# A change to a kernel

A Trainium2 kernel in raw Bass. Each change is traced through the code before it is run; then its result is given, and at the end why.

## The inputs

From the reference program:

~~~python
D_MODEL = 1024
BATCH = 1
SEQ = 512
DEPTH = 2
NSA_HEADS = 8
NSA_GROUPS = 2
NSA_HPG = NSA_HEADS // NSA_GROUPS
NSA_DK = 64
NSA_DV = 64
CMP_BLOCK = 32
CMP_STRIDE = 16
SLC_BLOCK = 64
N_SELECT = 16
WINDOW = 512
MLA_HEADS = 8
MLA_NOPE = 64
MLA_ROPE = 32
MLA_V = 64
MLA_Q_RANK = 384
MLA_KV_RANK = 256
ROPE_THETA = 10000.0
D_FF = 2816
N_MOD = 9
Q_BLOCK = 128
NORM_EPS = 1e-6
IN_SPLITS = (
    NSA_HEADS * NSA_DK,
    NSA_GROUPS * NSA_DK,
    NSA_GROUPS * NSA_DV,
    NSA_GROUPS * NSA_DK,
    NSA_GROUPS * NSA_DV,
    NSA_GROUPS * NSA_DK,
    NSA_GROUPS * NSA_DV,
    3 * NSA_HEADS,
    MLA_Q_RANK,
    MLA_KV_RANK,
    MLA_ROPE,
    2 * D_MODEL,
)
IN_TOTAL = sum(IN_SPLITS)
DEPTH_2 = 1
N_BRANCH = 4
BRANCH_WIDTH = 512
ML_HEADS = 4
ML_DK = 128
ML_DV = 128
FX_HEADS = 4
FX_DH = 128
LRU_WIDTH = 512
LRU_BLOCKS = 8
LRU_BLOCK = 64
CONV_WIDTH = 4
LRU_C = 8.0
GLA_HEADS = 4
GLA_DK = 64
GLA_DV = 128
GLA_RANK = 16
GLA_TAU = 16.0
D_FF_2 = 4 * D_MODEL
CHUNK = 64
def setup_inputs(seed=0):
    out = dict(first_inputs(seed))
    for name, value in second_inputs(seed + 1).items():
        if name != "x":
            out[name + "_2"] = value
    return out
def setup_inputs(seed=0):
    import zlib
    import numpy as np
    out = dict(_drawn_inputs(seed))
    spreads = {}
    factors = {'mla_q_norm': 8.0, 'mla_kv_norm': 3.878, 'fx_qnorm_g_2': 2.933, 'fx_knorm_g_2': 2.751}
    for name, (base, spread) in spreads.items():
        noise = np.random.default_rng([zlib.crc32(name.encode()), seed]).standard_normal(out[name].shape)
        drawn = base * np.exp(spread * noise) if base else spread * noise
        out[name] = __import__('jax').numpy.asarray(drawn.astype(out[name].dtype))
    for name, factor in factors.items():
        out[name] = (out[name] * factor).astype(out[name].dtype)
    return out
~~~

## The kernel

This version passes the check below. Parts that the changes do not touch are left out, as marked.

~~~python
S = 512
DM = 1024
FF1 = 22
FF2 = 32
NRAW = 5
NW = 3
AHEAD = 2
CHUNK_FF = 11
def chunks(n, step):
    return [(a, min(step, n - a)) for a in range(0, n, step)]
def plan():
    t, side = [], []
    def fm(name, nk, c):
        for k0, n in chunks(nk, 8):
            t.append((name, k0, n, c * 128, 128, True))
            if side:
                t.append(side.pop(0))
    def pair(n0, c0, n1, c1):
        t.append((n0, 0, 8, c0 * 128, 128, True))
        t.append((n1, 0, 8, c1 * 128, 128, True))
    def ffn(g, u, d, nf):
        for a, n in chunks(nf, CHUNK_FF):
# ... lines 23 to 39 left out
    def ada(l, groups):
        side.extend((f"ada{l}", 8 * g + k, 1, 0, 1024, False) for g in groups for k in range(8))
# ... lines 42 to 77 left out
    def tokens(name):
        for k0 in range(0, 8, 2):
            t.append((name, k0, 2, 0, 512, True))
    def gates(n):
        for m in range(8):
            fm("zg", 8, 8 * n + m)
    def merge(n):
        for m in range(8):
            fm(f"br{n}", 4, m)
# ... lines 87 to 112 left out
def columns():
    at, n = {}, 0
    for name, w in ([(f"{x}{l}", w) for l in range(2) for x, w in
                       (("bada", 72), ("qn", 3), ("kvn", 2), ("pek", 32), ("pev", 32))]
                    + [("fin", 8), ("n1", 8), ("n2", 8), ("bml", 13), ("bfx", 8), ("blru", 8), ("bgla", 8), ("bg", 32),
                       ("mlg", 4), ("fq", 1), ("fk", 1), ("cw", 16), ("cb", 4), ("lba", 4), ("lbx", 4), ("lam", 4),
                       ("gba", 2), ("glg", 4), ("half", 32),
                       ("ident", 128), ("ones", 128), ("sel", 512)]):
        at[name] = (n, w)
        n += w
    return at, n
def program(nc, A, OUT, stop=None):
# ... lines 125 to 128 left out
    ALU, ACT, AX = mybir.AluOpType, mybir.ActivationFunctionType, mybir.AxisListType
    MUL, ADD, SUB, MAX, MIN = ALU.mult, ALU.add, ALU.subtract, ALU.max, ALU.min
    V, SC, PO, TE = nc.vector, nc.scalar, nc.gpsimd, nc.tensor
    top = ExitStack()
    names = [0]
    def sem(name):
        return top.enter_context(nc.semaphore(name))
    class Queue:
        def __init__(self, name):
            self.sem, self.n, self.ops, self.seen = sem("s_" + name), 0, [], {}
        def __call__(self, waits, f, *args, inc=True, **named):
            need = {}
            for s, v in waits:
                if self.seen.get(s.name, 0) < v:
                    need[s.name] = (s, max(v, need.get(s.name, (s, 0))[1]))
            for k, (s, v) in need.items():
                self.seen[k] = v
            self.n += inc
            self.ops.append((list(need.values()), f, args, named, inc))
            return (self.sem, self.n)
        def last(self):
            return (self.sem, self.n)
        def run(self, eng):
            for waits, f, args, named, inc in self.ops:
                for s, v in waits:
                    eng.wait_ge(s, v)
                if f is not None:
                    i = f(*args, **named)
                    if inc:
                        i.then_inc(self.sem, 1)
        def dma(self, waits, s, dst, src):
            self(waits, lambda: nc.sync.dma_start(dst, src).then_inc(s, 16), inc=False)
    pe, act, dve, pool, sp = (Queue(x) for x in ("pe", "act", "dve", "pool", "sp"))
    def barrier():
        toks = [q.last() for q in (pe, act, dve, pool)]
        for q in (pe, act, dve, pool):
            q([t for t in toks if t[0] is not q.sem], None, inc=False)
    def sb(ctx, shape, dt=F32):
        names[0] += 1
        return ctx.enter_context(nc.sbuf_tensor(f"t{names[0]}", shape, dt))
    class Slot:
        def __init__(self, ap):
            self.ap, self.free, self.held = ap, [], False
        def done(self, *toks):
            self.free, self.held = list(toks), False
    class Ring:
        def __init__(self, slots):
            self.slots, self.i = slots, 0
        def take(self):
            s = self.slots[self.i % len(self.slots)]
            assert not s.held, "a buffer is taken before its release"
            self.i += 1
            s.held = True
            return s
        def next_held(self):
            return self.slots[self.i % len(self.slots)].held
    banks = [Slot(top.enter_context(nc.psum_tensor(f"ps{i}", [128, 512], F32))) for i in range(8)]
    B8 = Ring(banks)
# ... lines 187 to 189 left out
    raw = [sb(top, [128, 1024]) for _ in range(NRAW)]
# ... lines 191 to 195 left out
    tmp = Ring([Slot(sb(top, [128, 512])) for _ in range(4)])
    mod = sb(top, [128, 144])
    small = sb(top, [128, 96])
    def col(name, i=0, n=1):
        a, w = cols[name]
        assert i + n <= w
        return cst[:, a + i:a + i + n]
# ... lines 203 to 208 left out
    ntab = [0]
    def table(dst, src, *waits):
        sp.dma(waits, s_tab, dst, src)
        ntab[0] += 1
        return (s_tab, 16 * ntab[0])
# ... lines 214 to 217 left out
    IN = (s_in, 32)
# ... lines 219 to 222 left out
        def __init__(self):
            self.off, self.dma_n, self.split_n, self.next, self.released = 0, 0, 0, 0, set()
            self.rawfree = [[] for _ in range(NRAW)]
            self.wslots = Ring([Slot(i) for i in range(NW)])
            self.tiles = {}
        def load(self):
            i = self.dma_n
            name, k0, nk, c0, w, split = todo[i]
            n, s, off = nk * w, i % NRAW, self.off
            src = A["w"][off:off + 128 * n].rearrange("(p n) -> p n", p=128)
            sp.dma(self.rawfree[s], s_raw[s], raw[s][:, 0:n], src)
            self.off += 128 * n
            self.dma_n += 1
            t = Tile()
            t.i, t.n, t.w, t.raw, t.s = i, n, w, raw[s], s
            t.landed = (s_raw[s], 16 * (i // NRAW + 1))
            self.tiles[i] = t
        def release_raw(self, t, *toks):
            self.rawfree[t.s] = list(toks)
            self.released.add(t.i)
            while self.dma_n < len(todo) and self.dma_n - NRAW in self.released:
                self.load()
        def split(self):
            t = self.tiles[self.split_n]
            if todo[t.i][5]:
                w = self.wslots.take()
                t.slot, n = w, t.n
                h, lo = wh[w.ap], wl[w.ap]
                a = act([t.landed, *w.free], SC.activation, h[:, 0:n], t.raw[:, 0:n], ACT.Copy)
                t.tok = dve([a, t.landed, *w.free], V.tensor_tensor, lo[:, 0:n], t.raw[:, 0:n], h[:, 0:n].bitcast(F32), SUB)
                self.release_raw(t, t.tok)
            self.split_n += 1
        def get(self, name, k0, c0):
            i = self.next
            assert todo[i][0] == name and todo[i][1] == k0 and todo[i][3] == c0, (todo[i], name, k0, c0)
            self.next += 1
            while self.split_n <= i + AHEAD and self.split_n < self.dma_n:
                if self.split_n > i and todo[self.split_n][5] and self.wslots.next_held():
                    break
                self.split()
            t = self.tiles.pop(i)
            if todo[i][5]:
                w = t.w
                t.hi = lambda k: wh[t.slot.ap][:, k * w:(k + 1) * w]
                t.lo = lambda k: wl[t.slot.ap][:, k * w:(k + 1) * w]
            return t
        def done(self, t, tok):
            if todo[t.i][5]:
                t.slot.done(tok)
            else:
                self.release_raw(t, tok)
    st = Stream()
    for _ in range(NRAW):
        st.load()
    sp.dma([], s_in, x[:], A["x"].rearrange("(k p) s -> p k s", p=128))
    def mm(out, lhsT, rhs, start, stop, *waits, inc=False):
        return pe([*waits], TE.matmul, out, lhsT, rhs, start=start, stop=stop, inc=inc)
    class HL:
        def __init__(self, h, lo, n):
            self.h, self.l, self.tok = h, lo, [None] * n
    U = HL(uh, ul, 8)
    side = []
    def split_to(dst, k, src, *waits):
        a = act([*waits], SC.activation, dst.h[:, k, :], src, ACT.Copy)
        dst.tok[k] = dve([a, *waits], V.tensor_tensor, dst.l[:, k, :], src, dst.h[:, k, :].bitcast(F32), SUB)
        return dst.tok[k]
    def fm(bank, name, k0, nk, c, R, first=True, last=True, r0=None):
        r0 = k0 if r0 is None else r0
        k = 0
        for a, n in chunks(nk, 8):
            t = st.get(name, k0 + a, c * 128)
            for i in range(n):
                r = r0 + a + i
                s0, s1 = first and k == 0, last and k == nk - 1
                waits = [t.tok, R.tok[r]] + (bank.free if s0 else [])
                mm(bank.ap[:, :], t.hi(i), R.h[:, r, :], s0, False, *waits)
                mm(bank.ap[:, :], t.lo(i), R.h[:, r, :], False, False)
                tok = mm(bank.ap[:, :], t.hi(i), R.l[:, r, :], False, s1, inc=(i == n - 1))
                k += 1
            st.done(t, tok)
            if side:
                side.pop(0)()
        return tok
    def fm_steps(bank, name, c, R):
        t = st.get(name, 0, c * 128)
        for k in range(8):
            mm(bank.ap[:, :], t.hi(k), R.h[:, k, :], k == 0, False, t.tok, R.tok[k], *(bank.free if k == 0 else []))
            mm(bank.ap[:, :], t.lo(k), R.h[:, k, :], False, False)
            tok = mm(bank.ap[:, :], t.hi(k), R.l[:, k, :], False, k == 7, inc=(k == 7))
            if k == 7:
                st.done(t, tok)
            if k % 2:
                yield tok
    def fm_pair(b0, n0, c0, b1, n1, c1, R):
        ts = [st.get(n0, 0, c0 * 128), st.get(n1, 0, c1 * 128)]
        toks = [None, None]
        for k in range(8):
            for j, b in enumerate((b0, b1)):
                t = ts[j]
                mm(b.ap[:, :], t.hi(k), R.h[:, k, :], k == 0, False, t.tok, R.tok[k], *(b.free if k == 0 else []))
                mm(b.ap[:, :], t.lo(k), R.h[:, k, :], False, False)
                toks[j] = mm(b.ap[:, :], t.hi(k), R.l[:, k, :], False, k == 7, inc=(k == 7))
        for t, tok in zip(ts, toks):
            st.done(t, tok)
        return toks
# ... lines 328 to 343 left out
    def sumsq(ap, first, tok):
        if first:
            return pool([tok, *acc.free], PO.tensor_tensor, acc.ap[:], ap, ap, MUL)
        t = tmp.take()
        a = pool([tok, *t.free], PO.tensor_tensor, t.ap[:], ap, ap, MUL)
        b = pool([a], PO.tensor_tensor, acc.ap[:], acc.ap[:], t.ap[:], ADD)
        t.done(b)
        return b
# ... lines 352 to 367 left out
    def rstd_row(i, tok):
        dg = tmp.take()
        for b in range(4):
            a = dve([tok, *dg.free], V.tensor_scalar, dg.ap[:, 128 * b:128 * b + 128], ident, small[:, 32 + 4 * i + b:33 + 4 * i + b], None, MUL)
        bk = B8.take()
        bk.tok = mm(bk.ap[:, :], ones, dg.ap[:], True, True, a, *bk.free, inc=True)
        dg.done(bk.tok)
        return bk
    def apply(src, n, r, dst, scale, shift=None):
        free = pe.last()
        rest = []
# ... lines 379 to 391 left out
        return dst.tok[n - 1]
    def norm(src, n, parts, div, dst, scale, shift=None):
        t, used = rstd_cols([parts], [div], 1e-6)
        acc.done(used)
        for s in tail:
            s.done(used)
        tail.clear()
        return apply(src, n, rstd_row(0, t), dst, scale, shift)
# ... lines 400 to 402 left out
        def add(g, k):
            o = 72 * l + 8 * g
            t = st.get(f"ada{l}", 8 * g + k, 0)
            tok = dve([t.landed, tc], V.tensor_tensor_reduce, t.raw[:], t.raw[:], crow[:], 1.0, 0.0, MUL, ADD, mod[:, o + k:o + k + 1])
            st.done(t, tok)
            if k < 7:
                return
            tok = dve([tok, IN], V.tensor_tensor, mod[:, o:o + 8], mod[:, o:o + 8], col(f"bada{l}", 8 * g, 8), ADD)
            if g % 3 == 1:
                tok = dve([tok], V.tensor_scalar, mod[:, o:o + 8], mod[:, o:o + 8], 1.0, None, ADD)
            if g in (2, 8):
                tok = dve([tok], V.tensor_scalar, mod[:, o:o + 8], mod[:, o:o + 8], 0.5, None, MUL)
        return [lambda g=g, k=k: add(g, k) for g in groups for k in range(8)]
    def update(bank, tok, m, gate, sq, more=None):
# ... lines 417 to 444 left out
    def ffn(g, u, d, nf, gate, sq, extra=None, more=None):
        with ExitStack() as c:
# ... lines 447 to 449 left out
            H = HL(sb(c, [128, CHUNK_FF, 512], F32R), sb(c, [128, CHUNK_FF, 512], F32R), CHUNK_FF)
# ... lines 451 to 490 left out
    def attend(units, c, pt=None, spare=None, p=()):
        SB_, TB_, OB_ = Ring(banks[0:3]), Ring(banks[3:5] if spare else banks[3:6]), Ring(banks[5:7] if spare else banks[6:8])
        P = Ring([Slot(a) for a in p] + [Slot(sb(c, [128, 512])) for _ in range(4 - len(p))])
        PT = Ring([Slot(a) for a in pt or [sb(c, [128, 512]) for _ in range(3)]])
# ... lines 495 to 497 left out
        def s0(u):
            bk = SB_.take()
            L = u["L"]
            u["bk"], u["tq"] = bk, mm(bk.ap[:, 0:L], u["q"], u["k"], True, True, *u["waits"], *bk.free, inc=True)
        def s0b(u):
            bk, L, t = u["bk"], u["L"], u["tq"]
            bias, tb, slot = u["bias"]()
            p, s = P.take(), st4.take()
            u["p"], u["s"] = p, s
            a = dve([t, tb, *p.free, *s.free], V.tensor_tensor_reduce, p.ap[:, 0:L], bk.ap[:, 0:L], bias, 1.0, 3.0e38, ADD, MIN, s.ap[:, 0:1])
            bk.done(a)
            if slot is not None:
                slot.done(a)
            u["te"] = act([a], SC.activation, p.ap[:, 0:L], p.ap[:, 0:L], ACT.Exp, bias=s.ap[:, 0:1], scale=-1.0, accum_out=s.ap[:, 1:2])
# ... lines 512 to 558 left out
    SLOPE = [2.0 ** -(h + 1) for h in range(8)]
    def mla_nsa(l, oA, oB, toA, toB, c):
        with ExitStack() as c1:
# ... lines 562 to 625 left out
            with ExitStack() as c2:
                ckv, rope = oB[:, 0:2, :], oB[:, 2:4, :]
                cq, acc2 = mq[:, 4:7, :], mk[:, 7, :]
                Q = HL(sb(c2, [128, 3, 512], F32R), sb(c2, [128, 3, 512], F32R), 3)
                C = HL(sb(c2, [128, 2, 512], F32R), sb(c2, [128, 2, 512], F32R), 2)
# ... lines 631 to 713 left out
                def turn(dst, bank, t, j):
                    t0, t1 = tmp.take(), tmp.take()
                    a = dve([t, trope, *t0.free], V.tensor_tensor, t0.ap[64:96, :], bank.ap[64:96, :], rope[64:96, j, :], MUL)
                    b = dve([t, trope, *t1.free], V.tensor_tensor, t1.ap[64:96, :], bank.ap[96:128, :], rope[96:128, j, :], MUL)
                    o = pool([a, b, free], PO.tensor_tensor, dst, t0.ap[64:96, :], t1.ap[64:96, :], ADD)
                    t0.done(o)
                    t1.done(o)
                    return b, o
# ... lines 722 to 749 left out
            with ExitStack() as c2:
# ... lines 751 to 754 left out
                state = {}
                def bias_of(h, i, first, last):
                    def f():
                        if first:
                            s = bh.take()
                            state[h] = (s, dve([td, *s.free], V.tensor_scalar, s.ap[:], dist[:], -SLOPE[h], None, MUL))
                        s, t = state[h]
                        return s.ap[:, 384 - 128 * i:512], t, s if last else None
                    return f
                def close(o, tok, j):
                    def f(bk, t):
                        tok[j] = act([t], SC.activation, o[:, j, :], bk[:], ACT.Copy)
                        return tok[j]
                    return f
                for hh in range(4):
                    for i in range(4):
                        for br in range(2):
                            for g in range(2):
                                h = 4 * g + hh
                                units.append(dict(
                                    L=128 * i + 128, q=q[:, hh, 128 * i:128 * i + 128],
# ... lines 776 to 783 left out
                for j in range(4):
                    for i in range(4):
                        for h in (2 * j, 2 * j + 1):
                            p0 = 64 * (h % 2)
                            units.append(dict(
                                L=128 * i + 128, q=mq[0:96, h, 128 * i:128 * i + 128], k=mk[0:96, h, 0:128 * i + 128],
                                waits=[*tmq, *tmk, tmv], bias=lambda i=i: (mask[:, 384 - 128 * i:512], tmask, None), gate=None,
                                open=h % 2 == 0 and i == 0, first=True, end=True, pre=None,
                                out=lambda bk, p0=p0, i=i: bk[p0:p0 + 64, 128 * i:128 * i + 128],
# ... lines 793 to 796 left out
    def mix(l, gate):
        with ExitStack() as c:
# ... lines 799 to 801 left out
            OA = HL(sb(c, [128, 4, 512], F32R), sb(c, [128, 4, 512], F32R), 4)
            OB = HL(sb(c, [128, 4, 512], F32R), sb(c, [128, 4, 512], F32R), 4)
# ... lines 804 to 807 left out
            Y = HL(Yh, Yl, 8)
            for m in range(8):
# ... lines 810 to 824 left out
                s1.done(a)
                s0.done(split_to(Y, m, s0.ap[:], a))
            for m in range(8):
                b = B8.take()
                tok = fm(b, f"wo{l}", 0, 8, m, Y)
                tok = update(b, tok, m, gate, True)
            barrier()
        return tok
    def tokens(c, name, i):
        v = sb(c, [128, 4, 512])
        bt = tmp.take()
        tb = table(bt.ap[:], A["btok"][:, 512 * i:512 * i + 512], *bt.free)
        bs = tm(name, 8, 512, U, 2)
        for b in range(4):
            a = dve([bs[b].tok, tb], V.tensor_tensor, v[:, b, :], bs[b].ap[:], bt.ap[:], ADD)
            bs[b].done(a)
        bt.done(a)
        return v, a
    def feature(dst, name, i, bias, func=ACT.Identity, scale=1.0):
        b = B8.take()
        t = fm(b, name, 0, 8, i, U)
        a = act([t], SC.activation, dst, b.ap[:], func, bias=bias, scale=scale)
        b.done(a)
        return a
    def log_sigmoid(c, src, tok):
        t = sb(c, [128, 512])
        a = act([tok], SC.activation, t[:], src, ACT.Abs)
        a = act([a], SC.activation, t[:], t[:], ACT.Exp, scale=-1.0)
        a = act([a], SC.activation, t[:], t[:], ACT.Ln, bias=1.0)
        return dve([a, tok], V.scalar_tensor_tensor, t[:], src, 0.0, t[:], MIN, SUB), t
    class Gates:
        def __init__(self, n, sg, bgh, free):
            self.n, self.sg, self.bgh, self.free = n, sg, bgh, list(free)
            self.tok, self.m, self.tile, self.later = [None] * 8, 0, None, []
        def step(self, bank):
            if self.tile is None:
# ... lines 861 to 871 left out
        def settle(self):
            for i, b, t in self.later:
                a = act([t, *self.free], SC.activation, self.sg[:, i, :], b.ap[:], ACT.Tanh,
                        bias=self.bgh[:, 8 * self.n + i:8 * self.n + i + 1], scale=0.5)
                b.done(a)
                self.tok[i] = dve([a], V.tensor_scalar, self.sg[:, i, :], self.sg[:, i, :], 0.5, 0.5, MUL, ADD)
            self.later.clear()
        def __call__(self, n=1):
            for _ in range(n):
                self.settle()
                if self.m < 8:
                    self.step(lambda: banks[7])
        def run(self, n):
            for _ in range(n):
                if self.m < 8:
                    self.step(lambda: B8.take() if banks[7].held else banks[7])
        def flush(self):
            self.settle()
            while self.m < 8:
                self.run(4)
                self.settle()
    def merge(n, Y, merged, sg, g, tm_, out=None):
        g.flush()
        gone = pe.last()
        for m in range(8):
            b = B8.take()
            t = fm(b, f"br{n}", 0, 4, m, Y)
            if n == 0:
                a = dve([t, g.tok[m]], V.tensor_tensor, merged[:, m, :], sg[:, m, :], b.ap[:], MUL)
                b.done(a)
            else:
                a = dve([t, g.tok[m]], V.tensor_tensor, sg[:, m, :], sg[:, m, :], b.ap[:], MUL)
                b.done(a)
                a = dve([a, tm_[m]], V.tensor_tensor, merged[:, m, :], merged[:, m, :], sg[:, m, :], ADD)
            tm_[m] = a
            if out is not None:
                split_to(out, m, merged[:, m, :], a, gone)
    def head_norm(hs, toks, sq, gain, gate, Y, fill):
        ts = [pool([toks[h]], PO.tensor_tensor, sq[:, h, :], hs[:, h, :], hs[:, h, :], MUL) for h in range(4)]
        free = pe.last()
        fill.settle()
        fill.run(6)
        t, _ = rstd_cols([[(sq[:, h, :], ts[h])] for h in range(4)], [128], 1e-6)
        fill.run(2)
        rows = [rstd_row(h, t) for h in range(4)]
        fill.settle()
        fill.run(8)
        rest = []
        for h in range(5):
            if h < 4:
                r = rows[h]
                a = dve([r.tok], V.tensor_tensor, hs[:, h, :], hs[:, h, :], r.ap[:], MUL)
                r.done(a)
                a = dve([a], V.scalar_tensor_tensor, hs[:, h, :], hs[:, h, :], gain(h), gate[:, h, :], MUL, MUL)
                rest.append(act([a, free], SC.activation, Y.h[:, h, :], hs[:, h, :], ACT.Copy))
            if h > 0:
                Y.tok[h - 1] = dve([rest[h - 1], free], V.tensor_tensor, Y.l[:, h - 1, :], hs[:, h - 1, :], Y.h[:, h - 1, :].bitcast(F32), SUB)
    def second():
        B8.slots = banks[0:7]
        with ExitStack() as c:
            merged = sb(c, [128, 8, 512])
            Y = HL(sb(c, [128, 4, 512], F32R), sb(c, [128, 4, 512], F32R), 4)
            sg = sb(c, [128, 8, 512])
            tmg = [None] * 8
            bgh = sb(c, [128, 32])
            ffx = sb(c, [128, 512])
            rows = sb(c, [128, 512])
            nrm = dve([IN], V.tensor_scalar, bgh[:], col("bg", 0, 32), 0.5, None, MUL)
            act([nrm], None, inc=False)
            with ExitStack() as d:
                qk = sb(d, [128, 8, 512])
                mo = sb(d, [128, 4, 512])
                ai = sb(d, [4, 512])
# ... lines 945 to 949 left out
                for i in range(2):
                    b = (b0, b1)[i]
                    tqk = act([t01[i]], SC.activation, qk[:, i, :], b.ap[:], ACT.Identity, bias=col("bml", i))
                    b.done(tqk)
                for i in range(2, 8):
                    tqk = feature(qk[:, i, :], "zml", i, col("bml", i))
                b = B8.take()
                t = fm(b, "zml", 0, 8, 8, U)
                tr = act([t], SC.activation, rows[:], b.ap[:], ACT.Identity, bias=col("bml", 8))
                ti = act([t], SC.activation, ai[:], b.ap[64:68, :], ACT.Identity, bias=cst[64:68, cols["bml"][0] + 8:cols["bml"][0] + 9])
                b.done(ti)
                with ExitStack() as e:
                    tl, lf = log_sigmoid(e, rows[:], tr)
                    tF = dve([tl], V.tensor_tensor_scan, ffx[:], lf[:], lf[:], 0.0, ADD, ALU.bypass)
                for i in range(4):
                    bk = B8.take()
                    t = fm(bk, "zml", 0, 8, 9 + i, U)
                    a = dve([t], V.tensor_scalar, mo[:, i, :], bk.ap[:], col("bml", 9 + i), None, ADD)
                    bk.done(a)
                    a = act([a], SC.activation, mo[:, i, :], mo[:, i, :], ACT.Tanh, scale=0.5)
                    tmo = dve([a], V.tensor_scalar, mo[:, i, :], mo[:, i, :], 0.5, 0.5, MUL, ADD)
                v, tv = tokens(d, "zmlT", 0)
                fill = Gates(0, sg, bgh, [])
                a = dve([tF, ti], V.tensor_tensor, ai[:], ai[:], ffx[0:4, :], SUB)
                tm_ = dve([a], V.tensor_tensor_scan, mx[:], ai[:], ai[:], 0.0, MAX, MAX)
                tf = dve([tm_], V.tensor_tensor, fmx[:], mx[:], ffx[0:4, :], ADD)
                b = B8.take()
                for j in range(4):
                    t = pe([a, *b.free], TE.transpose, b.ap[:, 4 * j:4 * j + 4], ai[:, 128 * j:128 * j + 128], ident[0:4, 0:4])
                tac = dve([t], V.tensor_copy, acol[:].rearrange("p j h -> p (j h)"), b.ap[:, 0:16])
                b.done(tac)
                hs, hv = qk[:, 0:4, :], [None] * 4
                E = Ring([Slot(sb(d, [128, 512])) for _ in range(4)])
                for h in range(4):
# ... lines 984 to 986 left out
                    teb = mm(eb.ap[:], sel, fmx[:], True, True, tf, *eb.free, inc=True)
                    d0, d1 = tmp.take(), tmp.take()
                    te = act([teb, *d0.free], SC.activation, d0.ap[:], eb.ap[:], ACT.Exp, scale=-1.0)
                    eb.done(te)
# ... lines 991 to 1023 left out
            with ExitStack() as d:
# ... lines 1025 to 1064 left out
                for h in range(4):
                    for i in range(4):
                        def bias(h=h, i=i):
                            s, L = bh.take(), 128 * i + 128
                            a = dve([tfb, tfc, *s.free], V.tensor_scalar, s.ap[:, 0:L], fb[:, h, 0:L], fcol[:, i, h:h + 1], None, SUB)
                            a = dve([a, tmk], V.tensor_tensor, s.ap[:, L - 128:L], s.ap[:, L - 128:L], mask[:, 384:512], ADD)
                            return s.ap[:, 0:L], a, s
                        def close(bk, t, h=h):
                            return split_to(Y, h, bk[:], t, pe.last())
                        units.append(dict(
                            L=128 * i + 128, q=qk[:, h, 128 * i:128 * i + 128], k=qk[:, 4 + h, 0:128 * i + 128],
                            waits=[tqk, tv], bias=bias, gate=None, open=i == 0, first=True, end=True, pre=None,
                            out=lambda bk, i=i: bk[:, 128 * i:128 * i + 128],
                            v=lambda b, h=h: v[:, b, 128 * h:128 * h + 128], close=close if i == 3 else None))
                attend(units, d, [sq[:, 5 + i, :] for i in range(3)], fill, [ffx])
                ms.done(dve.last())
                fill.flush()
                barrier()
            merge(1, Y, merged, sg, fill, tmg)
            with ExitStack() as d:
                bd = sb(d, [128, 1024])
                t = st.get("lru", 0, 0)
                tbd = act([t.landed], SC.activation, bd[:], t.raw[:], ACT.Copy)
                st.done(t, tbd)
                sp8 = sb(d, [128, 4])
                s1 = sb(d, [128, 4])
                a = act([IN], SC.activation, s1[:], col("lam", 0, 4), ACT.Abs)
                a = act([a], SC.activation, s1[:], s1[:], ACT.Exp, scale=-1.0)
                a = act([a], SC.activation, s1[:], s1[:], ACT.Ln, bias=1.0)
                b_ = dve([IN], V.tensor_scalar, sp8[:], col("lam", 0, 4), -1.0, 0.0, MUL, MAX)
                a = dve([a, b_], V.tensor_tensor, sp8[:], sp8[:], s1[:], ADD)
                tsp = dve([a], V.tensor_scalar, sp8[:], sp8[:], -8.0, None, MUL)
                hb = sb(d, [128, 12])
                a = dve([IN], V.tensor_scalar, hb[:, 0:4], col("lba", 0, 4), 0.5, None, MUL)
                thb = dve([IN], V.tensor_scalar, hb[:, 4:8], col("lbx", 0, 4), 0.5, None, MUL)
                xc = sb(d, [128, 4, 512])
                xb = sb(d, [128, 2, 512])
                tx = [None] * 4
                for i in range(4):
                    a = feature(xb[:, i % 2, :], "zlru", i, col("blru", i)) if i < 2 else None
                    if a is None:
                        b = B8.take()
                        t = fm(b, "zlru", 0, 8, i, U)
                        a = act([t, tx[i - 2]], SC.activation, xb[:, i % 2, :], b.ap[:], ACT.Identity, bias=col("blru", i))
                        b.done(a)
                    src = xb[:, i % 2, :]
                    a = dve([a], V.tensor_scalar, xc[:, i, :], src, col("cw", 12 + i), col("cb", i), MUL, ADD)
                    for j in range(3):
                        n = 512 - (3 - j)
                        a = dve([a], V.scalar_tensor_tensor, xc[:, i, 3 - j:512], src[:, 0:n], col("cw", 4 * j + i), xc[:, i, 3 - j:512], MUL, ADD)
                    tx[i] = a
                gy = sb(d, [128, 4, 512])
                for i in range(4):
                    tgy = feature(gy[:, i, :], "zlru", 4 + i, col("blru", 4 + i), ACT.Gelu_apprx_tanh)
                fill = Gates(2, sg, bgh, tmg)
                R, I, T = sb(d, [128, 2, 512]), sb(d, [128, 2, 512]), sb(d, [128, 2, 512])
                for i in range(4):
                    j = i % 2
                    prev = dve.last()
                    ga, gx = B8.take(), B8.take()
                    t = mm(ga.ap[:], bd[:, 128 * i:128 * i + 128], xc[:, i, :], True, True, tbd, tx[i], *ga.free, inc=True)
                    a = act([t, thb, prev], SC.activation, R[:, j, :], ga.ap[:], ACT.Tanh, bias=hb[:, i:i + 1], scale=0.5)
                    ga.done(a)
                    t = mm(gx.ap[:], bd[:, 512 + 128 * i:640 + 128 * i], xc[:, i, :], True, True, *gx.free, inc=True)
                    a2 = act([t, thb, prev], SC.activation, I[:, j, :], gx.ap[:], ACT.Tanh, bias=hb[:, 4 + i:5 + i], scale=0.5)
                    gx.done(a2)
                    fill()
                    a = dve([a], V.tensor_scalar, R[:, j, :], R[:, j, :], 0.5, 0.5, MUL, ADD)
                    a = dve([a, tsp], V.tensor_scalar, R[:, j, :], R[:, j, :], sp8[:, i:i + 1], None, MUL)
                    a2 = dve([a2], V.tensor_scalar, I[:, j, :], I[:, j, :], 0.5, 0.5, MUL, ADD)
                    a2 = dve([a2], V.tensor_tensor, I[:, j, :], I[:, j, :], xc[:, i, :], MUL)
                    e1 = act([a], SC.activation, T[:, j, :], R[:, j, :], ACT.Tanh, scale=-1.0)
                    e2 = act([a], SC.activation, R[:, j, :], R[:, j, :], ACT.Exp)
                    s = tmp.take()
                    a = dve([e2, *s.free], V.tensor_tensor, s.ap[:], R[:, j, :], R[:, j, :], MUL)
                    a = dve([a, e1], V.scalar_tensor_tensor, T[:, j, :], s.ap[:], 1.0, T[:, j, :], ADD, MUL)
                    s.done(a)
                    a = act([a], SC.activation, T[:, j, :], T[:, j, :], ACT.Sqrt)
                    a = dve([a, a2], V.tensor_tensor, T[:, j, :], T[:, j, :], I[:, j, :], MUL)
                    a = dve([a], V.tensor_tensor_scan, xc[:, i, :], R[:, j, :], T[:, j, :], 0.0, MUL, ADD)
                    a = dve([a, tgy], V.tensor_tensor, xc[:, i, :], xc[:, i, :], gy[:, i, :], MUL)
                    fill()
                    split_to(Y, i, xc[:, i, :], a, tgy)
                barrier()
            merge(2, Y, merged, sg, fill, tmg)
            with ExitStack() as d:
                qk = sb(d, [128, 4, 512])
                gg = sb(d, [128, 4, 512])
                hs = sb(d, [128, 4, 512])
                bc, kd = hs[:, 0:2, :], hs[:, 2:4, :]
                t = st.get("gwa", 0, 0)
                with ExitStack() as e:
                    for i in range(2):
                        b = B8.take()
                        tok = mm(b.ap[:], t.raw[96:112, 128 * i:128 * i + 128], rows[96:112, :], True, True, t.landed, tr, *b.free, inc=True)
                        la = sb(e, [128, 512])
                        a = act([tok], SC.activation, la[:], b.ap[:], ACT.Identity, bias=col("gba", i))
                        b.done(a)
                        a, lt = log_sigmoid(e, la[:], a)
                        a = dve([a], V.tensor_scalar, lt[:], lt[:], 1.0 / 16.0, None, MUL)
                        m = sb(e, [128, 512])
                        z = dve([], V.memset, m[:], 1.0)
                        z = dve([z], V.memset, m[:].rearrange("p (n s) -> p n s", s=64)[:, :, 0:1], 0.0)
                        tbc = dve([a, z], V.tensor_tensor_scan, bc[:, i, :], m[:], lt[:], 0.0, MUL, ADD)
                    st.done(t, tok)
                    barrier()
                for i in range(4):
                    tqk = feature(qk[:, i, :], "zgla", i, col("bgla", i))
                dec = sb(d, [128, 2, 8])
                E1 = sb(d, [128, 2, 512])
                for i in range(2):
                    last = bc[:, i, :].rearrange("p (n s) -> p n s", s=64)[:, :, 63:64]
                    tdec = act([tbc], SC.activation, dec[:, i, :].unsqueeze(2), last, ACT.Exp)
                    a = dve([tbc], V.tensor_tensor, kd[:, i, :].rearrange("p (n s) -> p n s", s=64), last.broadcast_to([128, 8, 64]),
                            bc[:, i, :].rearrange("p (n s) -> p n s", s=64), SUB)
                    a = act([a], SC.activation, kd[:, i, :], kd[:, i, :], ACT.Exp)
                    a0 = act([tbc], SC.activation, E1[:, i, :], bc[:, i, :], ACT.Exp)
                    tq = dve([a0, tqk], V.scalar_tensor_tensor, qk[:, i, :], qk[:, i, :], 0.125, E1[:, i, :], MUL, MUL)
                    tkd = dve([a, tqk], V.tensor_tensor, kd[:, i, :], kd[:, i, :], qk[:, 2 + i, :], MUL)
                    a = act([tq], SC.activation, E1[:, i, :], bc[:, i, :], ACT.Exp, scale=-1.0)
                    tk = dve([a, tkd], V.tensor_tensor, qk[:, 2 + i, :], qk[:, 2 + i, :], E1[:, i, :], MUL)
                for i in range(4):
                    bk = B8.take()
                    t = fm(bk, "zgla", 0, 8, 4 + i, U)
                    s = tmp.take()
                    a = act([t, *s.free], SC.activation, s.ap[:], bk.ap[:], ACT.Identity, bias=col("bgla", 4 + i))
                    bk.done(a)
                    b_ = act([a], SC.activation, gg[:, i, :], s.ap[:], ACT.Tanh, scale=0.5)
                    b_ = dve([b_], V.tensor_scalar, gg[:, i, :], gg[:, i, :], 0.5, 0.5, MUL, ADD)
                    tgg = dve([a, b_], V.tensor_tensor, gg[:, i, :], gg[:, i, :], s.ap[:], MUL)
                    s.done(tgg)
                v, tv = tokens(d, "zglaT", 2)
                fill = Gates(3, sg, bgh, tmg)
                mask = sb(d, [128, 512])
                tmk = table(mask[:], A["cmask"], pe.last(), act.last(), dve.last(), pool.last())
                kdT = E1
                for i in range(2):
                    b = B8.take()
                    for j in range(4):
                        t = pe([tkd, *b.free], TE.transpose, b.ap[:, 128 * j:128 * j + 128], kd[:, i, 128 * j:128 * j + 128], ident)
                    tkt = act([t, tk], SC.activation, kdT[:, i, :], b.ap[:], ACT.Copy)
                    b.done(tkt)
                fill()
                st_ = sb(d, [128, 2, 8, 128])
                z = dve([], V.memset, st_[:, :, 0, :], 0.0)
                tst = z
                for i in range(2):
# ... lines 1212 to 1222 left out
                    for b in bk:
                        b.done(tst)
                    fill()
                hv = [None] * 4
                for h in range(4):
                    i, p0 = h // 2, 64 * (h % 2)
                    b = B8.take()
                    for j in range(4):
                        sl = slice(128 * j, 128 * j + 128)
                        t = mm(b.ap[:, sl], qk[p0:p0 + 64, 2 + i, sl], qk[p0:p0 + 64, i, sl], True, True, tq, tk, *b.free, inc=True)
                    s = tmp.take()
                    a = dve([t, tmk, *s.free], V.tensor_tensor, s.ap[:], b.ap[:], mask[:], MUL)
                    b.done(a)
                    fill()
                    b = B8.take()
                    for j in range(4):
                        sl = slice(128 * j, 128 * j + 128)
                        mm(b.ap[:, sl], v[:, j, 128 * h:128 * h + 128], s.ap[:, sl], True, False, a, *b.free)
                        for n in (2 * j, 2 * j + 1):
                            t = mm(b.ap[:, 64 * n:64 * n + 64], st_[p0:p0 + 64, i, n, :], qk[p0:p0 + 64, i, 64 * n:64 * n + 64],
                                   False, n == 2 * j + 1, tst, inc=True)
                    s.done(t)
                    hv[h] = act([t], SC.activation, hs[:, h, :], b.ap[:], ACT.Copy)
                    b.done(hv[h])
                barrier()
                head_norm(hs, hv, qk, lambda h: col("glg", h), gg, Y, fill)
                barrier()
            merge(3, Y, merged, sg, fill, tmg, U)
            for m in range(8):
                b = B8.take()
                tok = fm(b, "wo2", 0, 8, m, U)
                tok = update(b, tok, m, None, True)
            barrier()
        B8.slots = banks
        return tok
    for k in range(8):
        tok = sumsq(x[:, k, :], k == 0, IN)
    tok = [(acc.ap, tok)]
    done = [0]
    class Stop(Exception):
        pass
    def stage():
        done[0] += 1
        if stop is not None and done[0] == stop:
            raise Stop
    try:
        for f in ada(0, [0, 1], crow0, tcrow0):
            f()
        begin.close()
        fs = ExitStack()
        for l in range(2):
            for p in range(3):
# ... lines 1275 to 1308 left out
        tok = second()
# ... lines 1310 to 1318 left out
    def _(e):
        sp.run(e)
    @block.tensor
    def _(e):
        pe.run(e)
    @block.vector
    def _(e):
        dve.run(e)
    @block.scalar
    def _(e):
        act.run(e)
    @block.gpsimd
    def _(e):
        pool.run(e)
    top.close()
def tables():
# ... lines 1335 to 1343 left out
    tok = np.arange(4)[:, None] * 128 + p[None, :]
    d = (n * 16 + 31)[None, None, :] - tok[:, :, None]
    bc = np.where(d[:, :, None, :] <= 0, -slope[None, None, :, None] * d[:, :, None, :], f(1.0e30)).astype(f)
    bc = bc[:, :, [h for i in range(4) for h in (i, 4 + i)], :]
# ... lines 1348 to 1357 left out
    return {"dist": dist, "mask": mask, "bcmp": bcmp, "rope": rope.reshape(128, 1024), "cmask": np.tile(cm, (1, 4))}
def arrange(x):
# ... lines 1360 to 1362 left out
    M = {}
    def diag(blocks):
        n = len(blocks)
        a, b = blocks[0].shape
        out = np.zeros((n * a, n * b), f)
        for i, m in enumerate(blocks):
            out[i * a:i * a + a, i * b:i * b + b] = m
        return out
# ... lines 1371 to 1393 left out
    at, pieces, bias = 0, {}, {}
# ... lines 1395 to 1399 left out
    def pack(p, shape):
        out = np.zeros(shape, f)
        for n, o in (("mf", 0), ("ff", 32), ("mi", 64), ("ga", 96)):
            out[..., o:o + p[n].shape[-1]] = p[n]
        return out
# ... lines 1405 to 1420 left out
    for name, k0, nk, c0, w, _ in todo:
# ... lines 1422 to 1426 left out
    def put(name, a):
        o, n = cols[name]
        assert a.shape == (128, n), (name, a.shape, n)
        cst[:, o:o + n] = a
# ... lines 1431 to 1456 left out
def kernel(**inputs):
    import numpy as np
    import concourse.bacc as bacc
    from concourse import mybir
    from concourse.bass_utils import run_bass_kernel_spmd
    arrays = arrange(inputs)
    nc = bacc.Bacc("TRN2", target_bir_lowering=False, num_devices=1)
    A = {n: nc.dram_tensor(n, a.shape, mybir.dt.float32, kind="ExternalInput").ap() for n, a in arrays.items()}
    out = nc.dram_tensor("out", (DM, S), mybir.dt.float32, kind="ExternalOutput").ap()
    program(nc, A, out)
    r = run_bass_kernel_spmd(nc, [arrays], core_ids=[0])
    return np.ascontiguousarray(np.asarray(r.results[0]["out"]).T)[None]
~~~

## The check

Each version is built for the chip and then run in the instruction-level simulator with its race detector on. The run must end, and the outputs must be finite and agree with the reference within bounds. A version can fail by a data race, a semaphore race, a deadlock, NaN or inf, wrong values, a read of memory that it has not written, or a refusal by the build. The simulator fills memory that was never written with NaN and refuses most reads of bytes that still belong to an earlier tile.

## Change 1, to the kernel above

~~~diff
--- before.py
+++ after.py
@@ -161,7 +161,7 @@
     pe, act, dve, pool, sp = (Queue(x) for x in ("pe", "act", "dve", "pool", "sp"))
     def barrier():
         toks = [q.last() for q in (pe, act, dve, pool)]
-        for q in (pe, act, dve, pool):
+        for q in (act, dve, pool):
             q([t for t in toks if t[0] is not q.sem], None, inc=False)
     def sb(ctx, shape, dt=F32):
         names[0] += 1
@@ -846,12 +846,11 @@
         a = act([t], SC.activation, dst, b.ap[:], func, bias=bias, scale=scale)
         b.done(a)
         return a
-    def log_sigmoid(c, src, tok):
-        t = sb(c, [128, 512])
-        a = act([tok], SC.activation, t[:], src, ACT.Abs)
-        a = act([a], SC.activation, t[:], t[:], ACT.Exp, scale=-1.0)
-        a = act([a], SC.activation, t[:], t[:], ACT.Ln, bias=1.0)
-        return dve([a, tok], V.scalar_tensor_tensor, t[:], src, 0.0, t[:], MIN, SUB), t
+    def log_sigmoid(t, src, tok):
+        a = act([tok], SC.activation, t, src, ACT.Abs)
+        a = act([a], SC.activation, t, t, ACT.Exp, scale=-1.0)
+        a = act([a], SC.activation, t, t, ACT.Ln, bias=1.0)
+        return dve([a, tok], V.scalar_tensor_tensor, t, src, 0.0, t, MIN, SUB), t
     class Gates:
         def __init__(self, n, sg, bgh, free):
             self.n, self.sg, self.bgh, self.free = n, sg, bgh, list(free)
@@ -958,9 +957,11 @@
                 tr = act([t], SC.activation, rows[:], b.ap[:], ACT.Identity, bias=col("bml", 8))
                 ti = act([t], SC.activation, ai[:], b.ap[64:68, :], ACT.Identity, bias=cst[64:68, cols["bml"][0] + 8:cols["bml"][0] + 9])
                 b.done(ti)
-                with ExitStack() as e:
-                    tl, lf = log_sigmoid(e, rows[:], tr)
-                    tF = dve([tl], V.tensor_tensor_scan, ffx[:], lf[:], lf[:], 0.0, ADD, ALU.bypass)
+                ls = tmp.take()
+                act(ls.free, None, inc=False)
+                tl, lf = log_sigmoid(ls.ap[:], rows[:], tr)
+                tF = dve([tl], V.tensor_tensor_scan, ffx[:], lf, lf, 0.0, ADD, ALU.bypass)
+                ls.done(tF)
                 for i in range(4):
                     bk = B8.take()
                     t = fm(bk, "zml", 0, 8, 9 + i, U)
@@ -1098,7 +1099,8 @@
                 a = dve([IN], V.tensor_scalar, hb[:, 0:4], col("lba", 0, 4), 0.5, None, MUL)
                 thb = dve([IN], V.tensor_scalar, hb[:, 4:8], col("lbx", 0, 4), 0.5, None, MUL)
                 xc = sb(d, [128, 4, 512])
-                xb = sb(d, [128, 2, 512])
+                R, I, T = (sb(d, [128, 4, 512]) for _ in range(3))
+                xb = R[:, 0:2, :]
                 tx = [None] * 4
                 for i in range(4):
                     a = feature(xb[:, i % 2, :], "zlru", i, col("blru", i)) if i < 2 else None
@@ -1117,61 +1119,65 @@
                 for i in range(4):
                     tgy = feature(gy[:, i, :], "zlru", 4 + i, col("blru", 4 + i), ACT.Gelu_apprx_tanh)
                 fill = Gates(2, sg, bgh, tmg)
-                R, I, T = sb(d, [128, 2, 512]), sb(d, [128, 2, 512]), sb(d, [128, 2, 512])
+                tT, tI, tE = [None] * 4, [None] * 4, [None] * 4
                 for i in range(4):
-                    j = i % 2
-                    prev = dve.last()
                     ga, gx = B8.take(), B8.take()
                     t = mm(ga.ap[:], bd[:, 128 * i:128 * i + 128], xc[:, i, :], True, True, tbd, tx[i], *ga.free, inc=True)
-                    a = act([t, thb, prev], SC.activation, R[:, j, :], ga.ap[:], ACT.Tanh, bias=hb[:, i:i + 1], scale=0.5)
+                    a = act([t, thb, tx[3]], SC.activation, R[:, i, :], ga.ap[:], ACT.Tanh, bias=hb[:, i:i + 1], scale=0.5)
                     ga.done(a)
                     t = mm(gx.ap[:], bd[:, 512 + 128 * i:640 + 128 * i], xc[:, i, :], True, True, *gx.free, inc=True)
-                    a2 = act([t, thb, prev], SC.activation, I[:, j, :], gx.ap[:], ACT.Tanh, bias=hb[:, 4 + i:5 + i], scale=0.5)
+                    a2 = act([t, thb], SC.activation, I[:, i, :], gx.ap[:], ACT.Tanh, bias=hb[:, 4 + i:5 + i], scale=0.5)
                     gx.done(a2)
                     fill()
-                    a = dve([a], V.tensor_scalar, R[:, j, :], R[:, j, :], 0.5, 0.5, MUL, ADD)
-                    a = dve([a, tsp], V.tensor_scalar, R[:, j, :], R[:, j, :], sp8[:, i:i + 1], None, MUL)
-                    a2 = dve([a2], V.tensor_scalar, I[:, j, :], I[:, j, :], 0.5, 0.5, MUL, ADD)
-                    a2 = dve([a2], V.tensor_tensor, I[:, j, :], I[:, j, :], xc[:, i, :], MUL)
-                    e1 = act([a], SC.activation, T[:, j, :], R[:, j, :], ACT.Tanh, scale=-1.0)
-                    e2 = act([a], SC.activation, R[:, j, :], R[:, j, :], ACT.Exp)
+                    a = dve([a], V.tensor_scalar, R[:, i, :], R[:, i, :], 0.5, 0.5, MUL, ADD)
+                    a = dve([a, tsp], V.tensor_scalar, R[:, i, :], R[:, i, :], sp8[:, i:i + 1], None, MUL)
+                    tT[i] = act([a], SC.activation, T[:, i, :], R[:, i, :], ACT.Tanh, scale=-1.0)
+                    tE[i] = act([a], SC.activation, R[:, i, :], R[:, i, :], ACT.Exp)
+                    a2 = dve([a2], V.tensor_scalar, I[:, i, :], I[:, i, :], 0.5, 0.5, MUL, ADD)
+                    tI[i] = dve([a2], V.tensor_tensor, I[:, i, :], I[:, i, :], xc[:, i, :], MUL)
+                    fill()
+                for i in range(4):
                     s = tmp.take()
-                    a = dve([e2, *s.free], V.tensor_tensor, s.ap[:], R[:, j, :], R[:, j, :], MUL)
-                    a = dve([a, e1], V.scalar_tensor_tensor, T[:, j, :], s.ap[:], 1.0, T[:, j, :], ADD, MUL)
-                    s.done(a)
-                    a = act([a], SC.activation, T[:, j, :], T[:, j, :], ACT.Sqrt)
-                    a = dve([a, a2], V.tensor_tensor, T[:, j, :], T[:, j, :], I[:, j, :], MUL)
-                    a = dve([a], V.tensor_tensor_scan, xc[:, i, :], R[:, j, :], T[:, j, :], 0.0, MUL, ADD)
-                    a = dve([a, tgy], V.tensor_tensor, xc[:, i, :], xc[:, i, :], gy[:, i, :], MUL)
+                    a = dve([tE[i], *s.free], V.tensor_tensor, s.ap[:], R[:, i, :], R[:, i, :], MUL)
+                    tT[i] = dve([a, tT[i]], V.scalar_tensor_tensor, T[:, i, :], s.ap[:], 1.0, T[:, i, :], ADD, MUL)
+                    s.done(tT[i])
                     fill()
-                    split_to(Y, i, xc[:, i, :], a, tgy)
+                for i in range(4):
+                    tT[i] = act([tT[i]], SC.activation, T[:, i, :], T[:, i, :], ACT.Sqrt)
+                for i in range(5):
+                    if i < 4:
+                        a = dve([tT[i], tI[i]], V.tensor_tensor, T[:, i, :], T[:, i, :], I[:, i, :], MUL)
+                        a = dve([a], V.tensor_tensor_scan, xc[:, i, :], R[:, i, :], T[:, i, :], 0.0, MUL, ADD)
+                        tx[i] = dve([a, tgy], V.tensor_tensor, xc[:, i, :], xc[:, i, :], gy[:, i, :], MUL)
+                        tE[i] = act([tx[i]], SC.activation, Y.h[:, i, :], xc[:, i, :], ACT.Copy)
+                        fill(3)
+                    if i > 0:
+                        Y.tok[i - 1] = dve([tE[i - 1]], V.tensor_tensor, Y.l[:, i - 1, :], xc[:, i - 1, :], Y.h[:, i - 1, :].bitcast(F32), SUB)
                 barrier()
             merge(2, Y, merged, sg, fill, tmg)
             with ExitStack() as d:
                 qk = sb(d, [128, 4, 512])
                 gg = sb(d, [128, 4, 512])
                 hs = sb(d, [128, 4, 512])
+                E1 = sb(d, [128, 2, 512])
                 bc, kd = hs[:, 0:2, :], hs[:, 2:4, :]
                 t = st.get("gwa", 0, 0)
-                with ExitStack() as e:
-                    for i in range(2):
-                        b = B8.take()
-                        tok = mm(b.ap[:], t.raw[96:112, 128 * i:128 * i + 128], rows[96:112, :], True, True, t.landed, tr, *b.free, inc=True)
-                        la = sb(e, [128, 512])
-                        a = act([tok], SC.activation, la[:], b.ap[:], ACT.Identity, bias=col("gba", i))
-                        b.done(a)
-                        a, lt = log_sigmoid(e, la[:], a)
-                        a = dve([a], V.tensor_scalar, lt[:], lt[:], 1.0 / 16.0, None, MUL)
-                        m = sb(e, [128, 512])
-                        z = dve([], V.memset, m[:], 1.0)
-                        z = dve([z], V.memset, m[:].rearrange("p (n s) -> p n s", s=64)[:, :, 0:1], 0.0)
-                        tbc = dve([a, z], V.tensor_tensor_scan, bc[:, i, :], m[:], lt[:], 0.0, MUL, ADD)
-                    st.done(t, tok)
-                    barrier()
+                m = gg[:, 0, :]
+                z = dve([], V.memset, m, 1.0)
+                z = dve([z], V.memset, m.rearrange("p (n s) -> p n s", s=64)[:, :, 0:1], 0.0)
+                for i in range(2):
+                    b = B8.take()
+                    tok = mm(b.ap[:], t.raw[96:112, 128 * i:128 * i + 128], rows[96:112, :], True, True, t.landed, tr, *b.free, inc=True)
+                    la = gg[:, 1 + i, :]
+                    a = act([tok], SC.activation, la, b.ap[:], ACT.Identity, bias=col("gba", i))
+                    b.done(a)
+                    a, lt = log_sigmoid(E1[:, i, :], la, a)
+                    a = dve([a], V.tensor_scalar, lt, lt, 1.0 / 16.0, None, MUL)
+                    tbc = dve([a, z], V.tensor_tensor_scan, bc[:, i, :], m, lt, 0.0, MUL, ADD)
+                st.done(t, tok)
                 for i in range(4):
                     tqk = feature(qk[:, i, :], "zgla", i, col("bgla", i))
                 dec = sb(d, [128, 2, 8])
-                E1 = sb(d, [128, 2, 512])
                 for i in range(2):
                     last = bc[:, i, :].rearrange("p (n s) -> p n s", s=64)[:, :, 63:64]
                     tdec = act([tbc], SC.activation, dec[:, i, :].unsqueeze(2), last, ACT.Exp)
@@ -1189,7 +1195,7 @@
                     s = tmp.take()
                     a = act([t, *s.free], SC.activation, s.ap[:], bk.ap[:], ACT.Identity, bias=col("bgla", 4 + i))
                     bk.done(a)
-                    b_ = act([a], SC.activation, gg[:, i, :], s.ap[:], ACT.Tanh, scale=0.5)
+                    b_ = act([a, tbc], SC.activation, gg[:, i, :], s.ap[:], ACT.Tanh, scale=0.5)
                     b_ = dve([b_], V.tensor_scalar, gg[:, i, :], gg[:, i, :], 0.5, 0.5, MUL, ADD)
                     tgg = dve([a, b_], V.tensor_tensor, gg[:, i, :], gg[:, i, :], s.ap[:], MUL)
                     s.done(tgg)
@@ -1244,7 +1250,6 @@
                     s.done(t)
                     hv[h] = act([t], SC.activation, hs[:, h, :], b.ap[:], ACT.Copy)
                     b.done(hv[h])
-                barrier()
                 head_norm(hs, hv, qk, lambda h: col("glg", h), gg, Y, fill)
                 barrier()
             merge(3, Y, merged, sg, fill, tmg, U)
~~~

### Trace

1. The hunks in order.
 - `barrier()`: the PE queue no longer receives the waits; act, dve and pool still do.
 - `log_sigmoid` takes a destination AP instead of allocating.
 - mLSTM part: the `e` scope goes; scratch is a `tmp` slot `ls`, with an empty `act` wait on `ls.free`.
 - LRU part: `R, I, T` become [128,4,512], `xb` aliases `R[:, 0:2, :]`, and the loop is cut into four loops.
 - GLA gate part: `E1` is allocated early, `gg[:, 0]` holds `m`, `gg[:, 1+i]` holds `la`, `E1[:, i]` holds `lt`, and the inner barrier is removed.
 - GLA `gg` Tanh gains a wait on `tbc`.
 - GLA: the `barrier()` before `head_norm` is removed.

2. Does PE need the barrier? PE writes only PSUM and reads SBUF. Its PSUM writes carry `*b.free`. Its printed reads carry producer tokens: `fm` waits `t.tok, R.tok[r]`; the GLA gate matmul waits `t.landed, tr`; the `sel` matmul waits `tf`. Waits that `seen` used to elide after a barrier are now emitted, since `seen` is filled only by actual waits. In GLA, `v[:, j, ...]` has no `tv` wait, but `a` is a later DVE count than `tv` on the same semaphore, so it covers it. Other engines still wait for `pe.last()` at each barrier, so reused SBUF stays protected from PE's old reads. The unprinted matmuls in mla_nsa and attend cannot be judged; nothing printed breaks.

3. mLSTM scratch. `act(ls.free, None, inc=False)` emits the waits on ACT ahead of the Abs write. The later writer is `dve([a, tok], ...)`, which follows ACT. `ls.done(tF)` names the scan, the last reader. That slot is ordered.

4. LRU space: `bd` 4 KiB, `xc` 8, `R, I, T` 24, `gy` 8, so 44 KiB plus small columns. The GLA scope has `qk` 8, `gg` 8, `hs` 8, `E1` 4, `v` 8, `mask` 2, `st_` 8, which is 46 KiB and was already needed. The peak does not grow there.

5. LRU alias. At i=0 the Tanh writes `R[:, 0, :]`, which was `xb[0]`, read by the conv chains of tiles 0 and 2. The Tanh waits `tx[3]`, the last conv DVE count, and tile 3 is the last reader of `xb[1]`. `I` is a separate buffer, last used before the earlier barrier, which ACT still joins. Closed by `[t, thb, tx[3]]`.

6. LRU second half. Exp writes `R` on ACT, issued after the Tanh that reads it. DVE reads `R` only after `tE[i]`, and `T` after `tT[i]`. The scan overwrites `xc[:, i]`: PE's two reads of it precede `a2`, which DVE waited for in producing `tI[i]`. `tE` is reused for the Copy into `Y.h` only after its squared use at that index. `Y.h` against merge(1)'s PE reads: `tx[i]` waits `tgy`, whose feature matmuls come later on PE than merge(1). The subtraction at trip i=4 uses `tE[3]`. All four entries of `Y.tok` are filled. `fill(3)` settles between steps, so `banks[7]` is released each time.

7. GLA gates. `m` is memset on DVE with an empty wait list, over LRU memory; DVE joined the closing barrier. ACT writes `la` in `gg[:, 1]` and `gg[:, 2]`, different tiles for the two trips, likewise `E1[:, 0]` and `E1[:, 1]`. The last DVE reader is the scan `tbc`. Later ACT writes of `E1` wait `tbc`, and the `gg` Tanh now waits it too. The inner barrier is not missed here.

8. The last hunk: what did the barrier before `head_norm` order? The call is `head_norm(hs, hv, qk, ...)`, so `sq` is `qk`. Its first line is `pool([toks[h]], PO.tensor_tensor, sq[:, h, :], hs[:, h, :], hs[:, h, :], MUL)`. Pool thus writes `qk[:, h, :]` on all 128 partitions after only `hv[h]`.
 Who else touches those bytes? Head h uses `i, p0 = h // 2, 64 * (h % 2)`, reading `qk[p0:p0 + 64, 2 + i, sl]` and `qk[p0:p0 + 64, i, sl]`.
 - h=0: PE reads partitions 0..63 of `qk[:, 0]` and `qk[:, 2]`. ACT gives `hv[0]`.
 - h=1: PE reads partitions 64..127 of `qk[:, 0]` and `qk[:, 2]`, both in the score matmuls and in the `st_` matmuls.
 - h=2, 3: the same for `qk[:, 1]` and `qk[:, 3]`.

9. Can Pool be held by anything else? Queue waits are only those listed. The first Pool square needs the ACT count of `hv[0]`, which implies only head 0's matmuls. Pool's other join is the barrier closing the LRU scope, far earlier. No printed Pool instruction stands between head 0 and `head_norm`. So Pool may write `qk[:, 0, :]` while PE is still to read `qk[64:128, 0, :]` for head 1. Likewise the square for h=1 writes `qk[:, 1, :]` after `hv[1]`, while heads 2 and 3 still read it as their query. Python issue order across engines orders nothing; the Trainium skill's architecture page says the engines are independent and synchronise only through semaphores.

10. Do the other squares close? `qk[:, 2]` is written after `hv[2]`, and its readers were heads 0 and 1: ordered. `qk[:, 3]` is written after `hv[3]`, its last reader being head 3: ordered. Only rows 0 and 1 are exposed. The later head_norm writes to `hs` follow the PE reduction that depends on every square, and `Y` writes wait `free = pe.last()`; these stay ordered.

11. Weighing. Space, aliases and the PE-less barrier hold on the printed lines. The certain fault is the pair Pool write of `qk[:, 0:2]` against PE reads for heads 1 to 3, with no path between them. Pool is idle at that point and heads 1 to 3 have long PE, DVE and fill work ahead, so the write would really come early and spoil queries too. The race detector should report the unordered access before any value comparison; the forecast is a data race.

Verdict before the run: it fails with a data race (chance of passing: 3 in 100).

### Result

The version failed with a data race.

~~~text
RaceCondition: Single-core race (core 0)
WRITE(t137) without proper synchronization with prior op READ(t137) which is PE instruction #12821, but this WRITE is only synchronized with PE instructions through #12820.
Prior Instruction I-15749 :  PE Matmult out=[dt.float32@ps2_set:[[512, 128], [1, 128]]] in=[dt.float32@t137_set+131072:[[2048, 64], [1, 128]], dt.float32@t137_set+132096:[[2048, 64], [1, 128]]] start_tensor_calc=True stop_tensor_calc=True tile_size=(64, 128) tile_position=(64, 0)  update:S[s_pe]++1
Current Instruction I-29101 :  PL TensorTensor wait:S[s_act]>=1610 out=[dt.float32@t137_set:[[2048, 128], [1, 512]]] in=[dt.float32@t139_set:[[2048, 128], [1, 512]], dt.float32@t139_set:[[2048, 128], [1, 512]]] op=AluOpType.mult  update:S[s_pool]++1
~~~

## Trying a fix

Steps 8 and 9 found this fault: t137 is `qk`, I-29101 is Pool's square for h=0, synchronised only through PE #12820, and I-15749 (#12821) is head 1's score matmul on partitions 64..127. Every square must wait for head 3; `hv[3]` supplies that without restoring the barrier.

~~~diff
--- before.py
+++ after.py
@@ -1251,5 +1251,5 @@
                     hv[h] = act([t], SC.activation, hs[:, h, :], b.ap[:], ACT.Copy)
                     b.done(hv[h])
-                head_norm(hs, hv, qk, lambda h: col("glg", h), gg, Y, fill)
+                head_norm(hs, [hv[3]] * 4, qk, lambda h: col("glg", h), gg, Y, fill)
                 barrier()
             merge(3, Y, merged, sg, fill, tmg, U)
~~~

The first Pool square now waits for the ACT copy of head 3, which waited for PE's last matmul on `qk`; earlier PE reads and the earlier ACT copies of `hs` precede it. No count or space total changes, and no wait points backwards, so no deadlock arises. The remaining risk is a fault hidden behind this race, in the left-out lines of `rstd_cols` or in a place that relied on PE's barrier; a pass is likely. Chance of passing: 90 in 100.

The patched version passed the check.

The pass confirms that `hv[3]` orders the reported pair and that no further fault shows to the checker; it was not run on a chip. The patch cures the fault and leaves the barrier out. "Every square must wait for head 3" is false: square 0 needs only `hv[1]`, square 1 needs `hv[3]`, and squares 2 and 3 already had enough with `hv[2]` and `hv[3]`. The patch therefore orders square 0 after heads 2 and 3 as well, which it does not need.

## Why change 1 failed

The deciding rule is that engines are ordered only through semaphores, from the Trainium skill's architecture page. Before the change, the `barrier()` ahead of `head_norm` made Pool wait for PE's last count, so the scratch writes came after all heads' reads. A chip has the same missing order: an early Pool write would replace queries that later heads still need.

The trace in hindsight. Steps 8 and 9 decided it. The recount in step 10 holds: row 2 is last read by head 1 and written after `hv[2]`, and row 3 is last read by head 3 and written after `hv[3]`. The space sums of 44 and 46 KiB also hold. One detail of step 8 is false: the `st_` matmuls read only the query row `qk[p0:p0 + 64, i, ...]`, so `qk[:, 2]` is read in the score matmuls alone. This does not touch the verdict.

Step 2 left the unprinted matmuls open, and step 6's `banks[7]` release rests on the partly left-out `step`. Step 10's order for the `hs` writes rests on the left-out `rstd_cols`. The patched version keeps the PE-less barrier, the LRU aliases and the GLA scratch, and its pass settles those doubts for the checker only. The second exposed row, `qk[:, 1, :]`, is closed there by `hv[3]` too.

To carry over. When a barrier before a helper is removed and the helper reuses a buffer as scratch, list every engine that still reads or writes that buffer, and check that the waits before each scratch write cover the last access to its bytes by each of them, not only the access of the same index.
